# A change to a kernel

A Trainium2 kernel in raw Bass. Each change is traced through the code before it is run; then its result is given, and at the end why.

## The inputs

From the reference program:

~~~python
D_MODEL = 1024
BATCH = 1
SEQ = 256
DEPTH = 2
PLE_DIM = 256
D_FF = 2816
LN_EPS = 1e-5
DEEPNORM_ALPHA = (2 * DEPTH) ** 0.25
DEEPNORM_BETA = (8 * DEPTH) ** -0.25
MACARON_W = 0.5
RW_HEADS = 8
RW_HEAD = 64
RW_WIDTH = RW_HEADS * RW_HEAD
RW_DECAY_LORA = 64
RW_AAA_LORA = 64
RW_GATE_LORA = 160
RW_GN_EPS = 1e-5 * RW_HEAD
GLA_HEADS = 4
GLA_DK = 64
GLA_DV = 128
GLA_GATE_LORA = 16
GLA_GATE_NORM = 16.0
GLA_CHUNK = 64
GDN_HEADS = 4
GDN_DK = 128
GDN_DV = 128
GDN_CONV = 4
GDN_CHUNK = 64
HEAD_NORM_EPS = 1e-6
L2_EPS = 1e-6
N_BRANCH = 3
BRANCH_WIDTH = 512
RW_SPLITS = (RW_WIDTH, RW_WIDTH, RW_WIDTH, RW_DECAY_LORA, RW_AAA_LORA, RW_GATE_LORA)
GLA_SPLITS = (GLA_HEADS * GLA_DK, GLA_HEADS * GLA_DK, GLA_HEADS * GLA_DV, GLA_GATE_LORA, GLA_HEADS * GLA_DV)
GDN_QKV = GDN_HEADS * (2 * GDN_DK + GDN_DV)
GDN_SPLITS = (GDN_QKV, GDN_HEADS, GDN_HEADS, GDN_HEADS * GDN_DV)
RW_IN = sum(RW_SPLITS)
D_IN = sum(GROUP_SPLITS)
GRID_W = 64
CTX_LEN = 256
N_MIXERS = 2
def setup_inputs(seed=0):
    out = dict(first_inputs(seed))
    for name, value in second_inputs(seed + 1).items():
        if name != "x":
            out[name + "_2"] = value
    return out
def setup_inputs(seed=0):
    import zlib
    import numpy as np
    out = dict(_drawn_inputs(seed))
    spreads = {}
    factors = {'rw_w2': 8.0,
     'rw_a0': 8.0,
     'rw_a2': 3.638,
     'rw_k_k': 8.0,
     'rw_k_a': 8.0,
     'rw_r_k': 3.361,
     'rw_gn_g': 8.0,
     'rw_gn_b': 8.0,
     'gla_gk_w2': 8.0,
     'gla_norm_g': 8.0,
     'gdn_a_log': 3.57,
     'gdn_norm_g': 8.0,
     'ctx_2': 2.802,
     'norm_mix_w_2': 3.761,
     'attn_q_norm_2': 8.0,
     'attn_k_norm_2': 8.0,
     'hgrn_out_norm_2': 6.819,
     'norm_ffn_w_2': 3.311}
    for name, (base, spread) in spreads.items():
        noise = np.random.default_rng([zlib.crc32(name.encode()), seed]).standard_normal(out[name].shape)
        drawn = base * np.exp(spread * noise) if base else spread * noise
        out[name] = jnp.asarray(drawn.astype(out[name].dtype))
    for name, factor in factors.items():
        out[name] = (out[name] * factor).astype(out[name].dtype)
    return out
~~~

## The kernel

This version passes the check below. Parts that the changes do not touch are left out, as marked.

~~~python
from contextlib import ExitStack
import numpy as np
import concourse.bass as bass
from concourse import mybir
F32 = mybir.dt.float32
U32 = mybir.dt.uint32
ACT = mybir.ActivationFunctionType
ALU = mybir.AluOpType
AX = mybir.AxisListType
P = 128
D = 1024
KT = D // P
SEQ = 256
CTX = 256
DEPTH = 2
# ... lines 16 to 18 left out
ALPHA = (2 * DEPTH) ** 0.25
# ... lines 20 to 37 left out
    def due(self, sem, n=1):
        self.seen[sem.name] = self.seen.get(sem.name, 0) + n
        return self.seen[sem.name]
class Banks:
    def __init__(self, banks, filled, freed):
        self.banks, self.filled, self.freed = banks, filled, freed
        self.opened = self.taken = 0
    def next_free(self):
        return self.opened + 1
    def free_bank(self):
        self.opened += 1
        return self.banks[(self.opened - 1) % len(self.banks)]
# ... lines 50 to 82 left out
def two_blocks(nc, a, out):
    ctx = ExitStack()
    with ctx:
# ... lines 86 to 238 left out
        xT_dve_ready = sem("xT_dve_ready")
        xn_ready = sem("xn_ready")
        block_landed = [sem(f"block_landed{i}") for i in range(RING)]
        bank_all = ctx.enter_context(nc.psum_tensor("bank", [P, 8, 512], F32))
        psum = [bank_all[:, i] for i in range(8)]
        to_dve = Banks(psum[:4], dve_bank_filled, dve_bank_freed)
        to_act = Banks(psum[4:], act_bank_filled, act_bank_freed)
# ... lines 246 to 266 left out
        modp = sb("modp", [P, 304])
# ... lines 268 to 274 left out
        def at(off, *shape):
            n = int(np.prod(shape))
            assert off + n <= arena_cols, (off, shape, arena_cols)
# ... lines 278 to 292 left out
        def block_due(n):
            return 16 * sum(block_parts[n % RING:n + 1:RING])
        def sp_program(eng):
# ... lines 296 to 310 left out
            def ffn(w_gate, g0, w_up, u0, w_down, modulation=None, marks=(), streams=1):
                mine = []
                ffn_blocks.append(mine)
                for b in range(FT // 2):
                    mine.append(blocks[0])
                    load((0, 0, k_rows(w_gate, g0 + 256 * b, 256)), (0, 256, k_rows(w_up, u0 + 256 * b, 256)))
                    if b in marks:
                        modulation()
                for half in range(2 * streams):
                    for k0 in range(0, FT, 8):
                        mine.append(blocks[0])
                        load((0, 0, k_rows(w_down, 512 * (half % 2), 512)[:, k0:min(k0 + 8, FT)]))
# ... lines 323 to 325 left out
            first_loads(eng, load, wide, ffn)
            second_loads(load, wide, ffn)
            eng.wait_ge(result_ready, 2)
            eng.dma_start(out[0].rearrange("(t p) d -> p t d", p=P), xtok[:]).then_inc(result_stored, 16)
            eng.wait_ge(result_stored, 16)
        W = a["w_in"]
        RW0, GLA0, GDN0, GATE0 = 0, 1824, 3376, 5432
        def first_loads(eng, load, wide, ffn):
            ada = iter([(n // 12, n % 12 * 512) for n in range(DEPTH * 6 * D // 512)])
            homes = [0]
            def modulation(n):
                for _ in range(n):
                    l2, c0 = next(ada)
                    wide(a["ada_w_2"][l2], c0, 512)
            def modulation_at_home():
                l2, c0 = next(ada)
                if homes[0]:
                    eng.wait_ge(ada_used, homes[0])
                homes[0] += 1
                eng.dma_start(f_ada[:], k_rows(a["ada_w_2"][l2], c0, 512)).then_inc(ada_landed, 16)
            for l in range(DEPTH):
                ffn(a["ffn_w1"][l, 0], 0, a["ffn_w3"][l, 0], 0, a["ffn_w2"][l, 0], modulation_at_home, IN_FFN[0])
                modulation(IN_TRANSITION[l][0])
                load((0, 0, k_rows(W[l], 1536, 288)), (0, 288, k_rows(W[l], GLA0 + 1024, 16)),
                     (0, 304, k_rows(W[l], GDN0 + 1536, 8)))
                wide(W[l], 0, 1536)
                wide(W[l], GLA0, 1024)
                wide(W[l], GLA0 + 1040, 512)
                wide(W[l], GDN0, 1536)
                for n in range(3):
                    wide(W[l], GATE0 + 1024 * n, 1024)
                    if n == 2:
                        wide(W[l], GDN0 + 1544, 512)
                    load((None, 0, k_rows(a["w_branch"][l, n], 0, 1024)))
# ... lines 360 to 366 stand in the diff
        class Tensor(Side):
            def __init__(self, eng):
                super().__init__(eng)
                self.blocks = self.ada = self.ffns = 0
                self.to_release = 0
                self.landed = {}
            def mm(self, o, lhsT, rhs, start=True, stop=True):
                return self.e.matmul(o, lhsT, rhs, start=start, stop=stop, skip_group_check=True)
            def turn(self, o, x, n=P):
                return self.e.transpose(o, x, ident[0:n, 0:n])
            def release(self, mm):
                if self.to_release:
                    self.to_release -= 1
                    mm.then_inc(block_used, 1)
            def block(self, parts=1):
# ... lines 382 to 394 left out
        def pe_turn_x(pe, tts, banks):
            for tt, src in tts:
                pe.wait_ge(x_ready, pe.due(x_ready))
                for q in range(2):
                    pe.wait_ge(banks[q].freed, banks[q].next_free())
                    bank = banks[q].free_bank()
                    for k in range(4):
                        kt = 4 * q + k
                        mm = pe.turn(bank[:, k * P:(k + 1) * P], src[:, kt * P:(kt + 1) * P])
                        if k == 3:
                            mm.then_inc(banks[q].filled, 1)
        def pe_T(pe, blk, banks, c0, widths, T=SEQ, x=None):
            x = xT if x is None else x
            per = 512 // T
            for g in range(0, len(widths), per):
# ... lines 410 to 412 left out
                for j, w in enumerate(mine):
# ... lines 414 to 421 left out
        def pe_tok(pe, blk, banks, c0, w, lhs, tts=(0, 1), K=KT, start=True, last=True, opened=None):
            if opened is None:
                opened = []
                for _ in tts:
                    pe.wait_ge(banks.freed, banks.next_free())
                    opened.append(banks.free_bank())
            for tt, bank in zip(tts, opened):
                for k in range(K):
                    mm = pe.mm(bank[:, 0:w], lhs(k, tt), blk[:, k, c0:c0 + w], start and k == 0, last and k == K - 1)
                    if k == 0:
                        pe.release(mm)
                    if last and k == K - 1:
                        mm.then_inc(banks.filled, 1)
            return opened
# ... lines 436 to 439 left out
        class Ffn:
            def __init__(self, T, seq, S, x, c, s, T_, down):
# ... lines 442 to 448 left out
                self.kept, self.sum, self.u = at(down, 2, 256), at(down + 512, 2, 512), at(down + 1536, 256)
# ... lines 450 to 477 left out
        F_END = F_SUMS + 5376 + 6144
        f_ada = at(F_END, 8, 512)
        def before(f, what):
            return sum(what(x) for x in ffns[:f])
# ... lines 482 to 491 left out
        def pe_ffn7(pe, between, in_down=None):
# ... lines 493 to 535 left out
            for half in range(2 * w.streams):
                s, h = half // 2, 2 * passes_before(f) + half
                banks = psum[0:4] if half % 2 else psum[4:8]
                if half < 2:
                    ring_ = to_dve if half else to_act
                    pe.wait_ge(ring_.freed, ring_.next_free() + 3)
# ... lines 542 to 544 left out
                for j, (p0, p1) in enumerate(GROUPS):
# ... lines 546 to 641 left out
        def dve_ffn7(dve, apply, early_rows=None, in_down=None):
# ... lines 643 to 690 left out
            last = 2 * w.streams - 1
            for half in range(2 * w.streams):
                s, h = half // 2, 2 * passes_before(f) + half
                t0 = 11 + 3 * half
                more = half % 2 and half < last
# ... lines 696 to 701 left out
                if half < last:
# ... lines 703 to 716 left out
                add(w.sum[:, 0, 0:256], w.kept[:, 0], acc[2], down_taken)
# ... lines 718 to 720 left out
                add(w.sum[:, 1, 256:512], w.u, w.kept[:, 1])
                dve.wait_ge(down_products, 7 * h + 5)
                add(w.sum[:, 0, 256:512], w.sum[:, 1, 256:512], acc[3])
                apply(s, half % 2, 0, w.sum[:, 0].rearrange("p (a n) -> p a n", a=2), True)
                dve.wait_ge(down_products, 7 * h + 6)
                add(w.sum[:, 1, 0:256], w.u, acc[4])
                apply(s, half % 2, 1, w.sum[:, 1].rearrange("p (a n) -> p a n", a=2), False)
# ... lines 728 to 733 left out
                if half < last:
                    dve_T(dve, f, t0 + 4)
        def act_turn_x(act, tts):
            for tt, _ in tts:
# ... lines 738 to 808 left out
        def dve_layer_norm(dve, l, n, scale, gated=None, early=None):
            dve_residual_norm(dve, scale, gated, early)
            dve.wait_ge(ln_landed, dve.due(ln_landed, 32))
            if (l, n) != (DEPTH - 1, 3):
# ... lines 813 to 825 left out
        def act_std(act, n=2):
            for _ in range(n):
# ... lines 828 to 834 left out
        def act_ln_turn(act, l, n, tt, qs, between=None):
# ... lines 836 to 848 left out
        def ln_gb(l, n, kt):
            o = 32 * l + 8 * n + kt
            return ln_cols[:, o:o + 1], ln_cols[:, 64 + o:65 + o]
        def dve_ln_turn(dve, l, n, tt, q):
            dve.wait_ge(to_dve.filled, to_dve.next_filled())
            bank = to_dve.filled_bank()
            for k in range(4):
                g, b = ln_gb(l, n, 4 * q + k)
                ins = nc.vector.tensor_scalar(xT[:, 4 * q + k, tt * P:(tt + 1) * P], bank[:, k * P:(k + 1) * P], g, b,
                                              ALU.mult, ALU.add)
                done = to_dve.freed if k == 3 else dve_step
                ins.then_inc(done, dve.up(done))
                dve.wait_ge(done, dve.sent(done))
            dve.sem_inc(xT_dve_ready, dve.up(xT_dve_ready))
        def act_transition(act, l, n, early=None, middle=None):
            act_prepare_sqrt(act)
            if n != 3:
                act_std(act, 1)
            if early:
                early()
# ... lines 869 to 875 stand in the diff
            act.sem_inc(xT_ready, act.up(xT_ready))
            if n % 2:
                act.sem_inc(ffn_x_ready, act.up(ffn_x_ready))
            for _ in range(products - 1):
                act_ada_turn(act)
                act_ada_product(act)
            if products:
                act_ada_turn(act)
        def pe_transition(pe, l, n, early=None, middle=None):
            if early:
                early()
# ... lines 887 to 893 stand in the diff
            for _ in range(products - 1):
                pe_ada_turn(pe)
                pe_ada_product(pe)
            if products:
                pe_ada_turn(pe)
            pe.wait_ge(xT_dve_ready, pe.due(xT_dve_ready))
        X2 = [(0, xtok[:, 0]), (1, xtok[:, 1])]
        class Bump:
            def __init__(self, start):
                self.o = start
            def __call__(self, *shape):
                v = at(self.o, *shape)
                self.o += int(np.prod(shape))
                return v
        held = Bump(0)
# ... lines 909 to 930 left out
        def pool_mix(pool, l):
# ... lines 932 to 950 left out
            for j, n in enumerate(("rw_gn_g", "rw_gn_b")):
                by_parity = a[n][l:l + 1, :].rearrange("a (h r n) -> a h r n", r=2, n=64)
                for par, r_ in enumerate(CHUNKS):
                    e.dma_start(gnp[r_, j, 0:256].rearrange("p (h n) -> p h n", n=64),
                                by_parity[:, :, par].broadcast_to([C, 4, 64])).then_inc(mix_rows_landed, 16)
            for j, n in enumerate(("gla_norm_g", "gdn_norm_g")):
                e.dma_start(normg[:, j], a[n][l:l + 1, :].broadcast_to([P, P])).then_inc(mix_rows_landed, 16)
            for j, n in enumerate(("gdn_a_log", "gdn_dt_bias")):
# ... lines 959 to 992 left out
        assert m.o <= PREP_END
# ... lines 994 to 996 left out
        def pe_mix(pe, l):
# ... lines 998 to 1000 left out
            mm = pe.turn(bank[:, 0:P], rows[:])
# ... lines 1002 to 1006 left out
            for _ in range(3):
# ... lines 1008 to 1021 left out
            for tt in range(2):
                pe.wait_ge(to_act.freed, to_act.next_free())
                bank = to_act.free_bank()
                for c in range(2):
                    ct = slice(tt * P + 64 * c, tt * P + 64 * c + 64)
                    for lo, g2 in ((loT[:, 1, ct], g2a), (loT[0:32, 2, ct], g2b)):
                        for par, r_ in enumerate(CHUNKS):
# ... lines 1029 to 1041 left out
            pe_tok(pe, blk, to_act, 0, 512, x_lhs)
            pe.used()
            blk = pe.block()
            pe_tok(pe, blk, to_act, 0, 512, x_lhs)
# ... lines 1046 to 1051 left out
            for _ in range(3):
# ... lines 1053 to 1076 left out
        def pe_gates(pe, half):
            blk = pe.block()
            pe_tok(pe, blk, to_act, 0, 512, x_lhs)
            pe.used()
        def act_gate(act, half, tt, first=None, last=None):
# ... lines 1082 to 1090 left out
            if half == tt == 1 if last is None else last:
# ... lines 1092 to 1095 left out
        def pe_branch(pe, between=None, turn_last=False, by_parity=False):
            def turn(tt):
                pe.wait_ge(branch_ready, pe.due(branch_ready))
                pe.wait_ge(to_dve.freed, to_dve.next_free())
                bank = to_dve.free_bank()
                for k in range(4):
                    if by_parity:
                        for c in range(2):
                            o, i = k * P + 64 * c, 64 * (4 * c + k)
                            for r_ in CHUNKS:
                                mm = pe.mm(bank[r_, o:o + 64], br_tok[r_, tt, i:i + 64], ident[r_, r_])
                    else:
                        mm = pe.turn(bank[:, k * P:(k + 1) * P], br_tok[:, tt, k * P:(k + 1) * P])
                    if k == 3:
                        mm.then_inc(to_dve.filled, 1)
            def product(tt, half):
                pe_tok(pe, wide4, to_dve, half * 512, 512, lambda k, t: brT[:, k, t * P:(t + 1) * P], (tt,), K=4)
            turn(0)
# ... lines 1114 to 1117 left out
            if not turn_last:
                turn(1)
            product(0, 1)
            if turn_last:
                turn(1)
# ... lines 1123 to 1161 left out
        def pe_turn_merged(pe, tt):
            pe.wait_ge(merged_ready, pe.due(merged_ready))
            for q in range(2):
                pe.wait_ge(to_act.freed, to_act.next_free())
                bank = to_act.free_bank()
                for k in range(4):
                    kt = 4 * q + k
                    mm = pe.turn(bank[:, k * P:(k + 1) * P], merged[:, tt, kt * P:(kt + 1) * P])
                    if k == 3:
                        mm.then_inc(to_act.filled, 1)
        def pe_merged(pe):
            pe.wait_ge(xT_ready, pe.due(xT_ready))
            out_blocks = [pe.block()]
            pe_tok(pe, out_blocks[0], to_dve, 0, 512, x_lhs, (0,))
            pe_turn_merged(pe, 1)
            out_blocks.append(pe.block())
            pe_tok(pe, out_blocks[1], to_dve, 0, 512, x_lhs, (0,))
            pe.wait_ge(xT_ready, pe.due(xT_ready))
            for blk in out_blocks:
                pe_tok(pe, blk, to_dve, 0, 512, x_lhs, (1,))
# ... lines 1182 to 1192 left out
        def dve_mix(dve, l):
# ... lines 1194 to 1203 left out
            for n, mixer in enumerate((dve_rwkv, dve_gla, dve_gdn)):
# ... lines 1205 to 1306 left out
        def dve_rwkv(dve):
# ... lines 1308 to 1312 left out
            for gi, group in enumerate(groups):
# ... lines 1314 to 1329 left out
                for j, (dst, k, t, _) in enumerate(group):
# ... lines 1331 to 1409 left out
            for tt in range(2):
# ... lines 1411 to 1471 left out
                for j, op in enumerate((ALU.mult, ALU.add)):
# ... lines 1473 to 1585 left out
        def pe_rwkv(pe):
# ... lines 1587 to 1616 left out
            for tt in range(2):
# ... lines 1618 to 1621 left out
                for hp in range(4):
# ... lines 1623 to 1628 left out
                    for c in range(2):
                        ct = slice(tt * P + 64 * c, tt * P + 64 * c + 64)
                        for x, src in enumerate((k_T, bT)):
# ... lines 1632 to 1640 left out
                for c in range(2):
# ... lines 1642 to 1645 left out
                    def free_bank():
                        pe.wait_ge(to_dve.freed, to_dve.next_free())
                        return to_dve.free_bank()
                    def by_head(bank, terms, first, last):
                        for hp in range(4):
                            for i, (x, y) in enumerate(terms(hp)):
                                for r_ in CHUNKS:
                                    mm = pe.mm(bank[r_, hp * 64:(hp + 1) * 64], x[r_], y[r_],
                                               first and hp == i == 0, last)
# ... lines 1655 to 1703 left out
        gv_own = [[g(512) for _ in range(2)] for _ in range(2)]
        def act_gla(act):
            for tt in range(2):
                for c, r_ in enumerate(CHUNKS):
# ... lines 1708 to 1725 left out
            for l, h in enumerate(LEVELS):
# ... lines 1727 to 1733 left out
            for _ in range(2):
                act_head_std(act)
        def dve_gla(dve):
# ... lines 1737 to 1789 left out
            for l, h in enumerate(LEVELS):
                dve.wait_ge(decay_ready, dve.due(decay_ready))
                for i, (dst, src) in enumerate(((gQ, q), (gkF, k))):
# ... lines 1793 to 1850 left out
        def pe_gla(pe):
# ... lines 1852 to 1855 left out
            for tt in range(2):
                for hp in range(2):
                    o = tt * 256 + hp * P
                    mm = pe.turn(bank[:, o:o + P], gkend[:, hp * SEQ + tt * P:hp * SEQ + (tt + 1) * P])
# ... lines 1860 to 1863 left out
            def late_steps(l):
                first = sum(STEPS[:l])
# ... lines 1866 to 1874 left out
            for l in range(1 + len(LEVELS)):
# ... lines 1876 to 1882 left out
                for tt in range(2):
                    for hp in range(2):
                        for c, r_ in enumerate(CHUNKS):
                            o, t0 = (2 * tt + hp) * C, tt * P + c * C
                            for par, rows_ in enumerate(CHUNKS):
# ... lines 1888 to 2197 left out
        def pe_gdn(pe):
# ... lines 2199 to 2221 left out
            pe_tok(pe, gate_block, to_act, 0, 512, x_lhs, (0,))
# ... lines 2223 to 2230 left out
            for tt in range(2):
                toks = slice(tt * P, (tt + 1) * P)
                for t0 in (8, 4):
                    pe.wait_ge(to_dve.freed, to_dve.next_free())
                    bank = to_dve.free_bank()
                    for h in range(4):
                        mm = pe.turn(bank[:, h * P:(h + 1) * P], cv[:, t0 + h, toks])
# ... lines 2238 to 2241 left out
                for x, t0 in enumerate((4, 0)):
                    for h in range(4):
                        for c, r_ in enumerate(CHUNKS):
# ... lines 2245 to 2247 left out
            pe_tok(pe, gate_block, to_act, 0, 512, x_lhs, (1,))
# ... lines 2249 to 2301 left out
        def pe_ple_turn(pe):
# ... lines 2303 to 2305 left out
            for k in range(2):
                for tt in range(2):
                    o = k * SEQ + tt * P
                    mm = pe.turn(bank[:, o:o + P], p_tok[:, tt, k * P:(k + 1) * P])
                    if k and tt:
                        mm.then_inc(to_act.filled, 1)
        def pe_ple_projection(pe):
# ... lines 2313 to 2315 left out
            for half in range(2):
                pe_tok(pe, wide2, to_act, half * 512, 512, lambda k, tt: p_T[:, k, tt * P:(tt + 1) * P], K=2)
            pe.used()
        def pe_ple_gate(pe, between_tiles=None):
            pe.wait_ge(xT_ready, pe.due(xT_ready))
            blocks = [pe.block(), pe.block()]
            for tt in range(2):
                if tt and between_tiles:
                    between_tiles()
                for blk in blocks:
                    pe_tok(pe, blk, to_act, 0, 512, x_lhs, (tt,))
# ... lines 2327 to 2359 left out
                ins.then_inc(dve_step, dve.up(dve_step))
                dve.wait_ge(dve_step, dve.sent(dve_step))
                v.tensor_tensor(x, x, p_gate[:, half, tt], ALU.add).then_inc(dve_step, dve.up(dve_step))
                dve.wait_ge(dve_step, dve.sent(dve_step))
            return gated
        HID = FT * 512 + 1024
        xn = [at(HID, 2, D), at(F_END, 2, D)]
        MIX_W, FFN_W, ADA_B = 0, 16, 32
        mod = modp[:, 0:DEPTH * 96].rearrange("p (l a s) -> p l a s", l=DEPTH, s=2)
        Amod = modp[:, 208:272].rearrange("p (l w k s) -> p l w k s", l=DEPTH, w=2, k=KT)
        lbc = modp[:, 272:304]
        lb, omlb = lbc[:, 0:8], lbc[:, 8:16]
        stream_tok = (xtok, ctok)
        SH1, SC1, GT1, SH2, SC2, GT2 = range(6)
        ADA_BLOCKS = DEPTH * 6 * D // 512
# ... lines 2375 to 2382 stand in the diff
                pe.wait_ge(ada_landed, pe.due(ada_landed, 16))
                blk = f_ada
            else:
                blk = pe.block()
            pe.wait_ge(to_act.freed, to_act.next_free())
            bank = to_act.free_bank()
            for k in range(KT):
                for j in range(4):
                    mm = pe.mm(bank[32 * j:32 * j + 32, 0:P], c_wide[:, k], blk[:, k, j * P:(j + 1) * P],
                               k == 0, k == KT - 1)
                    if k == j == 0 and not home:
                        pe.release(mm)
                    if k == KT - 1 and j == 3:
                        mm.then_inc(to_act.filled, 1)
            if not home:
                pe.used()
        def pe_ada_turn(pe):
            pe.wait_ge(ada_rows_ready, pe.due(ada_rows_ready))
            pe.wait_ge(to_act.freed, to_act.next_free())
            bank = to_act.free_bank()
            pe.turn(bank[:, 0:P], ada_rows[:, pe.ada % 2]).then_inc(to_act.filled, 1)
            pe.ada += 1
        def ffn_ada(marks, product, turn):
            def between(b):
                if b - 1 in marks:
                    turn()
                if b in marks:
                    product()
            return between
        def act_ada_product(act, home=False):
            act.wait_ge(to_act.filled, to_act.next_filled())
            bank = to_act.filled_bank()
            act.e.copy(ada_rows[:, act.ada_rows % 2], bank[:, 0:P]).then_inc(to_act.freed, act.up(to_act.freed))
            act.wait_ge(to_act.freed, act.sent(to_act.freed))
            act.sem_inc(ada_rows_ready, act.up(ada_rows_ready))
            if home:
                act.sem_inc(ada_used, act.up(ada_used))
            act.ada_rows += 1
        def act_ada_turn(act):
            act.wait_ge(to_act.filled, to_act.next_filled())
            bank = to_act.filled_bank()
            n = act.ada
            ins = act.e.copy(modp[:, 8 * n:8 * n + 8].rearrange("p (j s) -> p j s", s=2),
                             bank[:, 0:P].rearrange("p (j m) -> p j m", j=4)[:, :, 0:2])
            ins.then_inc(to_act.freed, act.up(to_act.freed))
            act.wait_ge(to_act.freed, act.sent(to_act.freed))
            act.ada += 1
        def pe_turn_c(pe):
# ... lines 2431 to 2433 left out
            mm = pe.turn(bank[:, 0:16], rows[0:16, :], 16)
# ... lines 2435 to 2438 left out
            mm = pe.turn(bank[:, 0:P], ln_rows)
# ... lines 2440 to 2454 left out
        def act_first_loads(act):
# ... lines 2456 to 2458 left out
            for j, w in enumerate((a["ln_g"], a["ln_b"])):
                act.e.dma_start(ln_rows[64 * j:64 * j + 64, :], w.rearrange("l n (k p) -> (l n k) p", p=P)
                                ).then_inc(ln_rows_landed, 16)
        def pe_norm_mod(pe, streams, homes=None, shared=False):
            for s in streams:
                pe.wait_ge(xn_ready, pe.due(xn_ready, 2))
                for q in range(4):
                    ring_ = to_dve if shared and q % 2 else to_act
                    pe.wait_ge(ring_.freed, ring_.next_free())
                    bank = ring_.free_bank()
                    for j in range(2):
                        for tt in range(2):
                            kt = 2 * q + j
                            o = j * SEQ + tt * P
                            mm = pe.turn(bank[:, o:o + P], (homes or xn)[s][:, tt, kt * P:(kt + 1) * P])
                            if j and tt:
# ... lines 2475 to 2493 stand in the diff
        def act_norm_tiles(act, l, which, streams):
            act_prepare_sqrt(act)
            for s in streams:
                for tt in range(2):
                    act_std(act, 1)
                    t0 = s * SEQ + tt * P
                    for q in range(1 if (s, tt) == (streams[-1], 1) else 2):
                        act.wait_ge(to_act.filled, to_act.next_filled())
                        bank = to_act.filled_bank()
                        for j in range(4):
                            scale, shift = norm_cols(l, which, 4 * q + j, s)
                            ins = act.e.activation(xT[:, 4 * q + j, t0:t0 + P], bank[:, j * P:(j + 1) * P], ACT.Identity,
                                                   scale=scale, bias=shift)
                            done = to_act.freed if j == 3 else act_step
                            ins.then_inc(done, act.up(done))
                            act.wait_ge(done, act.sent(done))
            act.sem_inc(xT_ready, act.up(xT_ready))
        def dve_norm_last(dve, l, which, s):
# ... lines 2512 to 2521 left out
            dve.sem_inc(xT_dve_ready, dve.up(xT_dve_ready))
        def dve_norm_half(dve, l, which, s):
            for q in (1, 3):
                dve.wait_ge(to_dve.filled, to_dve.next_filled())
                bank = to_dve.filled_bank()
                for j in range(2):
                    kt = 2 * q + j
                    scale, shift = norm_cols(l, which, kt, s)
                    ins = nc.vector.tensor_scalar(xT[:, kt, s * SEQ:(s + 1) * SEQ], bank[:, j * SEQ:(j + 1) * SEQ],
# ... lines 2531 to 2534 left out
            dve.sem_inc(xT_dve_ready, dve.up(xT_dve_ready))
# ... lines 2536 to 2542 left out
        def act_norm_evict(act, l, which, streams, shared=False):
            for s in streams:
                for q in range(0, 4, 2 if shared else 1):
                    act.wait_ge(to_act.filled, to_act.next_filled())
                    bank = to_act.filled_bank()
                    for j in range(2):
                        kt = 2 * q + j
                        sh = mod[:, l, (SH1, SH2)[which] * KT + kt, s:s + 1]
                        ins = act.e.activation(xT[:, kt, s * SEQ:(s + 1) * SEQ], bank[:, j * SEQ:(j + 1) * SEQ],
                                               ACT.Identity, scale=Amod[:, l, which, kt, s:s + 1], bias=sh)
# ... lines 2553 to 2573 left out
        def dve_norm_tile(dve, s, tt, homes=None):
            dve_rstd(dve, 2 * s + tt)
            ins = nc.vector.tensor_scalar((homes or xn)[s][:, tt], stream_tok[s][:, tt], small[:, 4:5], None, ALU.mult)
            ins.then_inc(dve_step, dve.up(dve_step))
            dve.wait_ge(dve_step, dve.sent(dve_step))
            dve.sem_inc(xn_ready, dve.up(xn_ready))
# ... lines 2580 to 2590 left out
        def dve_gate_diagonals(dve, l, which, streams, diag):
            for i, (s, q) in enumerate(gate_groups(streams)):
# ... lines 2593 to 2634 left out
        def pe_gate_rows(pe, streams, diag, banks=to_dve):
# ... lines 2636 to 2655 left out
        def dve_gated_residual(dve, streams, tmp, early=None):
# ... lines 2657 to 2668 left out
        oT = t(8, 512)
# ... lines 2670 to 2673 left out
        qT = oT
# ... lines 2675 to 2683 left out
        def pe_attention(pe):
            pe.wait_ge(xT_ready, pe.due(xT_ready))
            blks = []
            for n in range(5):
                for b in range(3 if n < 4 else 0):
                    if n == 0:
                        blks.append(pe.block())
                    pe_tok(pe, blks[b], to_act, 0, 512 if b < 2 else 256, x_lhs, (QKV_ORDER[n],))
                if n == 3:
                    for _ in range(2):
# ... lines 2694 to 2701 left out
                for src, nq in ((qk_tok[:, QKV_ORDER[n - 1]], 2), (kk[:].rearrange("p a b -> p (a b)"), 1)):
                    for q in range(nq):
                        pe.wait_ge(to_act.freed, to_act.next_free())
                        bank = to_act.free_bank()
                        for k in range(4):
                            o = (4 * q + k) * P
                            mm = pe.turn(bank[:, k * P:(k + 1) * P], src[:, o:o + P])
# ... lines 2709 to 2712 left out
                if n == 3:
                    for tt in range(4):
                        pe_tok(pe, blks[2], to_act, 256, 256, x_lhs, (tt,))
# ... lines 2716 to 2720 left out
            def scores(u):
# ... lines 2722 to 2724 left out
                for q in (qt,) if s == 0 else range(2):
                    for par, r_ in enumerate(CHUNKS):
# ... lines 2727 to 2730 left out
            def turn_probs(u):
# ... lines 2732 to 2735 left out
                for par in range(2):
                    for k in range(4):
                        o = k * P if s == 0 else k % 2 * SEQ + k // 2 * P
                        mm = pe.turn(turn_pair[:, par, k * P:(k + 1) * P], Pb[:, u % 2, par, o:o + P])
                    mm.then_inc(probs_turned, 1)
            def weigh(u):
# ... lines 2742 to 2748 left out
                nk, w = (4, P) if s == 0 else (2, SEQ)
                for k in range(nk):
                    for par, r_ in enumerate(CHUNKS):
                        mm = pe.mm(bank[r_, qt * P:qt * P + w], av_tok[:, 2 * s + k, g_], PT[:, u % 4, par, k * w:(k + 1) * w],
                                   k == 0, k == nk - 1)
                if s or qt:
                    mm.then_inc(values_weighed, 1)
            for u in range(len(units) + 3):
                if u < len(units):
                    scores(u)
                if 2 <= u < len(units) + 2:
                    turn_probs(u - 2)
                if u >= 3:
                    weigh(u - 3)
# ... lines 2763 to 2770 stand in the diff
            return bank_all[:, 4 + 2 * (u % 2):6 + 2 * (u % 2)]
        turn_pair = bank_all[:, 2:4]
        def by_query(u, x):
            n = 2 if units_stream(u) == 0 else 4
            return x[:, 4 * (u % 2):4 * (u % 2) + n]
        def units_stream(u):
            return int(u >= 16)
        def probs(u, j):
            return Pb[:, u % 2, j] if units_stream(u) == 0 else Pb[:, u % 2, j // 2, j % 2 * SEQ:(j % 2 + 1) * SEQ]
        def act_attention(act):
            e = act.e
            for n in range(5):
                if n < 4:
                    tt = QKV_ORDER[n]
# ... lines 2785 to 2849 left out
        def dve_attention(dve):
# ... lines 2851 to 2937 left out
            def keep_o(n):
                dve.wait_ge(values_weighed, n + 1)
                ins = v.tensor_copy(oT[:, n % 8, n // 8 * SEQ:(n // 8 + 1) * SEQ], psum[n % 2][:, 0:SEQ])
# ... lines 2941 to 2996 left out
        def pe_hgrn(pe):
# ... lines 2998 to 3028 left out
            def late_unit(u):
                if u % 2 == 0:
                    late[0] = pe.block()
                pe_tok(pe, late[0], to_act, 0, 512, x_lhs, (u % 2,))
# ... lines 3033 to 3035 left out
            for _ in range(2):
                blk = pe.block()
                pe_tok(pe, blk, to_act, 0, 512, x_lhs, (2, 3))
# ... lines 3039 to 3041 left out
            for _ in range(2):
# ... lines 3043 to 3046 left out
            for l in range(1 + len(LEVELS)):
                late_unit(l)
                pe.wait_ge(level_ready, pe.due(level_ready))
                for tt in range(2):
                    pe.wait_ge(to_dve.freed, to_dve.next_free())
                    bank = to_dve.free_bank()
                    for h in range(KT):
                        for c, r_ in enumerate(CHUNKS):
# ... lines 3055 to 3102 left out
            def turn_readout(tt):
                pe.wait_ge(readout_ready, pe.due(readout_ready))
                for q in range(2):
                    pe.wait_ge(to_act.freed, to_act.next_free())
                    bank = to_act.free_bank()
                    for k in range(4):
                        kt = 4 * q + k
                        mm = pe.turn(bank[:, k * P:(k + 1) * P], ho[:, tt, kt * P:(kt + 1) * P])
                        if k == 3:
                            mm.then_inc(to_act.filled, 1)
            turn_readout(0)
            pe.wait_ge(xT_ready, pe.due(xT_ready))
            out_blocks = [pe.block()]
            pe_tok(pe, out_blocks[0], to_dve, 0, 512, x_lhs, (0,))
            turn_readout(1)
# ... lines 3118 to 3126 stand in the diff
                    pe.wait_ge(to_act.freed, to_act.next_free())
                    bank = to_act.free_bank()
                    for j in range(4):
                        o = (4 * b + j) * SEQ + tt * P
                        mm = pe.turn(bank[:, j * P:(j + 1) * P], src[:, o:o + P])
                        if j == 3:
                            mm.then_inc(to_act.filled, 1)
        def act_hgrn(act):
            e = act.e
            def evict(dst, f=None):
                act.wait_ge(to_act.filled, to_act.next_filled())
                bank = to_act.filled_bank()
                src = bank[:] if len(dst.shape) == 2 else bank[:].rearrange("p (a t) -> p a t", a=2)
                ins = e.activation(dst, src, f) if f else e.copy(dst, src)
                ins.then_inc(to_act.freed, act.up(to_act.freed))
# ... lines 3142 to 3194 left out
            for l, h in enumerate(LEVELS):
# ... lines 3196 to 3247 left out
        def dve_hgrn(dve):
# ... lines 3249 to 3315 left out
            for l, h in enumerate(LEVELS):
                for back in (1, 0):
                    dve.wait_ge(decay_ready, dve.due(decay_ready))
                    for i, (dst, src) in enumerate(((hQ, hq), (hK, hk[back]))):
# ... lines 3320 to 3382 left out
        def second_loads(load, wide, ffn):
            wide(a["attn_w_qkv_2"][0], 0, 1536)
            wide(a["attn_w_o_2"][0], 0, D)
            ffn(a["ffn_w_in_2"][0], 0, a["ffn_w_in_2"][0], D_FF, a["ffn_w_out_2"][0], streams=2)
# ... lines 3387 to 3390 left out
            ffn(a["ffn_w_in_2"][1], 0, a["ffn_w_in_2"][1], D_FF, a["ffn_w_out_2"][1])
        def pe_parameters(pe, j):
# ... lines 3393 to 3398 left out
            bank = to_act.free_bank()
            pe.turn(bank[:, 0:P], rows[:])
            mm = pe.turn(bank[:, P:P + 16], lb_rows[0:16, :], 16)
            mm.then_inc(to_act.filled, 1)
        def act_parameters(act):
            act.sem_inc(ada_ready, act.up(ada_ready))
            act.wait_ge(to_act.filled, to_act.next_filled())
            bank = to_act.filled_bank()
            act.e.copy(cols[:], bank[:, 0:P]).then_inc(act_step, act.up(act_step))
            act.wait_ge(act_step, act.sent(act_step))
            act.e.copy(lbc[:, 0:16], bank[:, P:P + 16]).then_inc(to_act.freed, act.up(to_act.freed))
            act.wait_ge(to_act.freed, act.sent(to_act.freed))
            act.sem_inc(parameter_cols_ready, act.up(parameter_cols_ready))
            act.wait_ge(lb_max_ready, act.due(lb_max_ready))
            act.e.activation(lbc[:, 0:16], lbc[:, 0:16], ACT.Exp).then_inc(lb_exp_ready, act.up(lb_exp_ready))
# ... lines 3414 to 3424 stand in the diff
            act_attention(act)
            act_norm_tiles(act, 0, 1, (0, 1))
            act.sem_inc(ffn_x_ready, act.up(ffn_x_ready))
            act_ffn7(act, gate_rows_at(lambda: act_gate_rows(act, (0, 1))), lambda half: act_first_stream(act, half),
                     lambda: act_norm_std(act, (0,)))
            act_norm_std(act, (1,))
            act_hgrn(act)
            act_norm_tiles(act, 1, 1, (0,))
            act.sem_inc(ffn_x_ready, act.up(ffn_x_ready))
            act_ffn7(act, gate_rows_at(lambda: act_gate_rows(act, (0,))))
            act_prepare_sqrt(act)
            act_std(act)
        def dve_parameters(dve):
            v = nc.vector
            dve.wait_ge(ada_ready, dve.due(ada_ready))
            dve.wait_ge(parameter_cols_ready, dve.due(parameter_cols_ready))
            for l in range(DEPTH):
# ... lines 3442 to 3444 left out
                for w_, (part, col) in enumerate(((SC1, MIX_W), (SC2, FFN_W))):
# ... lines 3446 to 3494 left out
        def pool_second_inputs(pool):
# ... lines 3496 to 3499 left out
            for l in range(DEPTH):
# ... lines 3501 to 3503 left out
                        ).then_inc(lb_rows_landed, 16)
            e.dma_start(ctok[:], a["ctx_2"][0].rearrange("(t p) d -> p t d", p=P)).then_inc(ctx_landed, 16)
        def second_pool(pool):
            e = pool.e
            pool.wait_ge(ln_used, pool.due(ln_used))
            for j, n in enumerate(("attn_q_norm_2", "attn_k_norm_2")):
                e.dma_start(qkn[:, j], a[n][0:1, :].broadcast_to([P, 64])).then_inc(qk_norm_landed, 16)
            pool.wait_ge(ln_cols_used, pool.due(ln_cols_used))
            e.dma_start(cst[:, LVL0:LVL0 + 3 * P], a["cst"][:, LVL0:LVL0 + 3 * P]).then_inc(lvl_landed, 16)
            pool.wait_ge(lnp_free, pool.due(lnp_free))
            e.dma_start(lnp[:, 1], a["hgrn_out_norm_2"][0:1, :].broadcast_to([P, D])).then_inc(out_norm_landed, 16)
            pool.wait_ge(out_norm_used, pool.due(out_norm_used))
            e.dma_start(lnp[:, 1], a["final_norm_w_2"].rearrange("(a n) -> a n", a=1).broadcast_to([P, D])
                        ).then_inc(final_norm_landed, 16)
        def first_pe(pe):
            pe_turn_x(pe, X2, (to_act, to_act))
            pe_turn_c(pe)
            pe.wait_ge(c_cols_ready, pe.due(c_cols_ready))
            ada = [ffn_ada(marks, lambda: pe_ada_product(pe, True), lambda: pe_ada_turn(pe)) for marks in IN_FFN]
            for l in range(DEPTH):
                last = l == DEPTH - 1
                pe_ffn7(pe, ada[0])
                pe_transition(pe, l, 0)
                pe_mix(pe, l)
                pe_transition(pe, l, 1)
                pe_ffn7(pe, ada[1], (lambda half, j: pe_parameters(pe, j)) if last else None)
                if last:
                    pe_transition(pe, l, 2, lambda: pe_ple_turn(pe), lambda: pe_ple_projection(pe))
                    pe_ple_gate(pe, lambda: pe_norm_mod(pe, (1,)))
                else:
                    pe_transition(pe, l, 2)
                    pe_ple_turn(pe)
                    pe_ple_projection(pe)
                    pe_ple_gate(pe)
                    pe_transition(pe, l, 3)
        def first_act(act):
            act_turn_x(act, X2)
            act.sem_inc(ffn_x_ready, act.up(ffn_x_ready))
            act_turn_c(act)
            ada = [ffn_ada(marks, lambda: act_ada_product(act, True), lambda: act_ada_turn(act)) for marks in IN_FFN]
            for l in range(DEPTH):
                last = l == DEPTH - 1
                act_ffn7(act, ada[0])
                act_transition(act, l, 0)
                act_mix(act, l)
                act_transition(act, l, 1)
                act_ffn7(act, ada[1], (lambda half: act_parameters(act)) if last else None)
                if last:
                    act_transition(act, l, 2, lambda: act_ple_turn(act), lambda: act_ple_projection(act))
                    act_norm_std(act, (1,))
                    act_ple_gate(act, lambda: act_norm_evict(act, 0, 0, (1,)))
                else:
                    act_transition(act, l, 2)
                    act_ple_turn(act)
                    act_ple_projection(act)
                    act_ple_gate(act)
                    act_transition(act, l, 3)
            act.sem_inc(ln_cols_used, act.up(ln_cols_used))
            act_prepare_sqrt(act)
            act_std(act, 1)
        def first_dve(dve):
# ... lines 3565 to 3568 left out
            for l in range(DEPTH):
                last = l == DEPTH - 1
# ... lines 3571 to 3578 left out
                if last:
# ... lines 3580 to 3582 left out
                dve_layer_norm(dve, l, 3, 1.0, dve_ple(dve), None if last else lambda: dve_T(dve, dve.ffns, 0))
                if last:
                    dve_ln_rows(dve, 1.0)
        def first_pool(pool):
            e = pool.e
            e.dma_start(cst[:], a["cst"]).then_inc(consts_landed, 16)
            def ln(l, n):
                for j, w in enumerate((a["ln_g"], a["ln_b"])):
                    e.dma_start(lnp[:, j], w[l, n:n + 1, :].broadcast_to([P, D])).then_inc(ln_landed, 16)
            for l in range(DEPTH):
# ... lines 3593 to 3596 left out
                for n in range(1, 4):
# ... lines 3598 to 3600 left out
                    if n == 2:
                        if l == DEPTH - 1:
# ... lines 3603 to 3605 left out
        def _(eng):
            sp_program(eng)
        @block.tensor
        def _(eng):
            pe_program(eng)
        @block.scalar
        def _(eng):
            act = Side(eng)
            act.gates = act.ada = act.ada_rows = act.ffns = 0
# ... lines 3615 to 3620 left out
        def _(eng):
# ... lines 3622 to 3628 left out
        def _(eng):
# ... lines 3630 to 3632 left out
NAMES = ["x", "p", "ln_g", "ln_b", "ffn_w1", "ffn_w3", "ffn_w2", "w_in", "rw_mu", "rw_w0", "rw_w2", "rw_a0", "rw_a2",
# ... lines 3634 to 3650 left out
~~~

## The check

Each version is built for the chip and then run in the instruction-level simulator with its race detector on. The run must end, and the outputs must be finite and agree with the reference within bounds. A version can fail by a data race, a semaphore race, a deadlock, NaN or inf, wrong values, a read of memory that it has not written, or a refusal by the build. The simulator fills memory that was never written with NaN and refuses most reads of bytes that still belong to an earlier tile.

## Change 1, to the kernel above

~~~diff
--- before.py
+++ after.py
@@ -360,7 +360,8 @@
                 wide(a["w_o"][l], 0, 1024)
                 modulation(IN_TRANSITION[l][1])
                 ffn(a["ffn_w1"][l, 1], 0, a["ffn_w3"][l, 1], 0, a["ffn_w2"][l, 1], modulation_at_home, IN_FFN[1])
-                modulation(IN_TRANSITION[l][2])
+                for _ in range(IN_TRANSITION[l][2]):
+                    modulation_at_home()
                 load((None, 0, k_rows(a["ple_w_proj"][l], 0, 1024)))
                 wide(a["ple_w_gate"][l], 0, 1024)
                 modulation(IN_TRANSITION[l][3])
@@ -869,7 +870,7 @@
             act_ln_turn(act, l, n, 0, (0, 1), lambda: act_std(act, 1))
             products = IN_TRANSITION[l][n]
             if products:
-                act_ada_product(act)
+                act_ada_product(act, n == 2)
             if middle:
                 middle()
             act_ln_turn(act, l, n, 1, (0,))
@@ -887,7 +888,7 @@
             pe_turn_x(pe, X2[:1], (to_act, to_act))
             products = IN_TRANSITION[l][n]
             if products:
-                pe_ada_product(pe)
+                pe_ada_product(pe, n == 2)
             if middle:
                 middle()
             pe_turn_x(pe, X2[1:], (to_act, to_dve))
@@ -2375,8 +2376,8 @@
         ada_rows = at(arena_cols - 2 * P, 2, P)
         ln_rows = at(arena_cols - 3 * P, P)
         lb_rows = at(arena_cols - 3 * P, P)
-        IN_TRANSITION = ((0, 0, 0, 0), (0, 0, 0, 0))
-        IN_FFN = ((2, 3, 5, 7, 8, 9), (2, 3, 5, 7, 8, 9))
+        IN_TRANSITION = ((2, 0, 1, 0), (2, 0, 1, 0))
+        IN_FFN = ((3, 5, 7, 8, 9), (3, 5, 7, 9))
         assert sum(sum(n) for n in IN_TRANSITION) + DEPTH * sum(len(m) for m in IN_FFN) == ADA_BLOCKS
         def pe_ada_product(pe, home=False):
             if home:
@@ -2475,19 +2476,18 @@
                                 mm.then_inc(ring_.filled, 1)
             if shared:
                 pe.wait_ge(xT_dve_ready, pe.due(xT_dve_ready))
-        def pe_norm_tiles(pe, streams):
-            for s in streams:
-                for tt in range(2):
-                    pe.wait_ge(xn_ready, pe.due(xn_ready))
-                    for q in range(2):
-                        ring_ = to_dve if (s, tt, q) == (streams[-1], 1, 1) else to_act
-                        pe.wait_ge(ring_.freed, ring_.next_free())
-                        bank = ring_.free_bank()
-                        for j in range(4):
-                            kt = 4 * q + j
-                            mm = pe.turn(bank[:, j * P:(j + 1) * P], xn[s][:, tt, kt * P:(kt + 1) * P])
-                        mm.then_inc(ring_.filled, 1)
-            pe.wait_ge(xT_dve_ready, pe.due(xT_dve_ready))
+        def pe_norm_tile(pe, s, tt, last=False):
+            pe.wait_ge(xn_ready, pe.due(xn_ready))
+            for q in range(2):
+                ring_ = to_dve if last and q else to_act
+                pe.wait_ge(ring_.freed, ring_.next_free())
+                bank = ring_.free_bank()
+                for j in range(4):
+                    kt = 4 * q + j
+                    mm = pe.turn(bank[:, j * P:(j + 1) * P], xn[s][:, tt, kt * P:(kt + 1) * P])
+                mm.then_inc(ring_.filled, 1)
+            if last:
+                pe.wait_ge(xT_dve_ready, pe.due(xT_dve_ready))
         def norm_cols(l, which, kt, s):
             k = (SH1, SH2)[which] * KT + kt
             return Amod[:, l, which, kt, s:s + 1], mod[:, l, k, s:s + 1]
@@ -2763,8 +2763,12 @@
             pe.wait_ge(oT_ready, pe.due(oT_ready))
             for half in range(2):
                 blk = pe.block()
-                pe_tok(pe, blk, to_dve, 0, 512, lambda k, tt: oT[:, k, tt * P:(tt + 1) * P], (0, 1, 2, 3))
+                for n in range(4):
+                    pe_tok(pe, blk, to_dve, 0, 512, lambda k, tt: oT[:, k, tt * P:(tt + 1) * P], (n,))
+                    if half and n:
+                        pe_norm_tile(pe, (n - 1) // 2, (n - 1) % 2)
                 pe.used()
+            pe_norm_tile(pe, 1, 1, True)
         def attention_units():
             return [(i, 0, qt) for i in range(8) for qt in range(2)] + [(i, 1, 0) for i in range(8)]
         def score_pair(u):
@@ -3118,9 +3122,10 @@
             out_blocks.append(pe.block())
             pe_tok(pe, out_blocks[1], to_dve, 0, 512, x_lhs, (0,))
             pe.wait_ge(xT_ready, pe.due(xT_ready))
-            for blk in out_blocks:
+            for n, blk in enumerate(out_blocks):
                 pe_tok(pe, blk, to_dve, 0, 512, x_lhs, (1,))
                 pe.used()
+                pe_norm_tile(pe, 0, n, bool(n))
         def pe_turn_heads(pe, src):
             for tt in range(2):
                 for b in range(2):
@@ -3414,11 +3419,9 @@
             act.wait_ge(lb_exp_ready, act.sent(lb_exp_ready))
         def second_pe(pe):
             pe_attention(pe)
-            pe_norm_tiles(pe, (0, 1))
             pe_ffn7(pe, gate_rows_at(lambda: pe_gate_rows(pe, (0, 1), diag, to_act)),
                     lambda half, j: pe_first_stream(pe, half, j))
             pe_hgrn(pe)
-            pe_norm_tiles(pe, (0,))
             pe_ffn7(pe, gate_rows_at(lambda: pe_gate_rows(pe, (0,), diag7, to_act)))
         def second_act(act):
             act_std(act)
~~~

### Trace

1. The hunks in order.
   - SP: the layer's third transition count now loads through `modulation_at_home` (`f_ada`, `ada_landed`, `ada_used`) instead of the weight ring.
   - ACT and PE transitions: the first product takes `home = (n == 2)`.
   - Constants: `IN_TRANSITION = ((2, 0, 1, 0), (2, 0, 1, 0))`, `IN_FFN = ((3, 5, 7, 8, 9), (3, 5, 7, 9))`. They decide when `modp` columns are written.
   - `pe_norm_tiles` becomes `pe_norm_tile(pe, s, tt, last)`: `xn_ready`, `to_act`, `to_dve`, `xT_dve_ready`.
   - Attention output: products are issued per token tile, with norm turns between them in half 1.
   - `pe_hgrn`: a norm turn follows each of the two last products.
   - `second_pe`: both `pe_norm_tiles` calls go.

2. Does the block count agree? The transitions give 3 + 3 = 6, and the FFNs give 2 × (5 + 4) = 18. The sum is 24, and `ADA_BLOCKS` = 2·6·1024/512 = 24. The assert holds.

3. Do SP and PE agree on home against ring? SP per layer loads 5 home blocks in the first FFN, 2 ring blocks by `modulation(IN_TRANSITION[l][0])`, 4 home blocks in the second FFN, then 1 home block. PE in transition 0 runs `pe_ada_product(pe, False)` and then one loop trip of `pe_ada_product(pe)`, both on the ring. In transition 2 it makes one product with home True, and the loop has 0 trips. The column order from the iterator `ada` is 0-4, 5-6, 7-10, 11 for layer 0 and 12-16, 17-18, 19-22, 23 for layer 1. The counter `act.ada` follows the same order. This closes.

4. Does the home handshake count correctly? Before home load h > 0, SP waits `ada_used >= h`. ACT increments once per home product, and 10 per layer give 20 in all. PE waits on `ada_landed` by a further 16 each time. At most one load is in flight, so one DMA cannot fill another's count. Closed.

5. Are products and turns paired? In the second FFN, b = 3, 5, 7, 9 make products and b = 4, 6, 8, 10 make turns; the loop has 11 trips, so the turn at b = 10 exists. In the first FFN, b = 8 does product 7's turn's successor: the turn of 7, then product 8; b = 9 turns 8 and makes 9; b = 10 turns 9. Transition 0 runs product, turn, product, turn on both engines, each step taking one `to_act` bank in the same order. Closed.

6. Could the home block at transition 2 collide with `xn[1] = at(F_END, 2, D)`, which shares columns with `f_ada`? In the last layer `act_norm_std(act, (1,))` comes after `act_transition(act, l, 2, ...)`, whose `act_ada_product` waits for PE's last read of `f_ada`. The DVE writer calls `dve_rstd(dve, 2 * s + tt)`, which by its name depends on that std, though its wait is left out. The addresses of the PLE buffers are left out too. No fault is visible here.

7. When must all modulation columns exist? In the last layer `pe_ffn7(pe, ada[1], ... pe_parameters)` and `act_ffn7(act, ada[1], (lambda half: act_parameters(act)) ...)` run parameters in the second FFN's down part. `act_parameters` begins with `act.sem_inc(ada_ready, ...)`. Before the change, all 24 blocks had been turned by b = 10 of that FFN, so the signal was true. Now block 23 is produced in `act_transition(act, l, 2)`, which ACT reaches only after that `act_ffn7`. So `ada_ready` is raised with 23 blocks written.

8. Which bytes are missing? `act_ada_turn` with n = 23 writes `modp[:, 184:192]`. Block 23 has l2 = 1 and c0 = 11·512 = 5632, the second half of `GT2` in layer 1. No printed line writes these columns earlier; `modp` is its own tensor `sb("modp", [P, 304])`.

9. Does the consumer touch them at that point? `dve_parameters` waits `ada_ready` and `parameter_cols_ready`, then runs `for l in range(DEPTH)`. The printed inner loop names only `SC1` and `SC2`, blocks 14-15 and 20-21 for layer 1, which are written. The three lines before it are left out. The layout speaks for them: `cols` is copied from a 128-column bank, `ADA_B = 32`, and 32 + 2·48 = 128, so it holds one bias column for each of the 48 (part, tile) columns of both layers, `GT2` included. Printed `act_norm_evict` reads shifts straight from `mod`, and `act_ada_turn` adds no bias, so the bias has to be added to `mod` in between. The wait on `ada_ready` is the point that guards it. An add over `mod[:, 1]` reads 184:192 unwritten.

10. Could that DVE work run later than block 23's turn? ACT stands in `act_parameters` at `act.wait_ge(lb_max_ready, ...)` before leaving the FFN. If the increment lies in the left-out body of `dve_parameters`, DVE has passed the `ada_ready` wait while ACT is still there, and it is fed only through that function's waits. ACT cannot yet have turned block 23. Even if the NaN there were overwritten later, columns 184:192 would come back without bias.

11. Attention's norm turns: PE makes half 1 products 0 and 1, then waits `xn_ready` for tile 0; after n = 2 comes tile 1, after n = 3 tile 2, and then tile 3 with `last`. `to_dve` order stays eight products then the last q = 1 turn, and the `to_act` order is unchanged. Progress needs DVE to normalise tile 0 before taking product n = 2; that DVE order is left out. No fault is printed.

12. HGRN: is `xT` rewritten under a product? `act_norm_tiles` for tile 0 writes tokens 0-127, while the remaining product reads tokens 128-255 through `x_lhs`. The tile 0 products were issued earlier, and the Trainium skill's tensor engine page states that MATMULs start and complete in program order, so `to_act.filled` covers them. Tile 1 is written after both of its products. Closed.

13. Weighing: rings, home counts and norm turns hold where printed. The fault met first is the early `ada_ready`: one modulation block is deferred past the parameter step of the last layer, so the bias add is expected to read `modp[:, 184:192]` before any write. The simulator holds NaN in those bytes. The exact add is in left-out lines, so some chance of a pass remains. The forecast is a read of never-written memory.

Verdict before the run: it reads memory that it has not written, or goes out of bounds (chance of passing: 30 in 100).

### Result

The version read memory that it had not written, or went out of bounds.

~~~text
RuntimeError: Attempt to read data for sbuf tensor modp (id: 19) accessed memory that's partially uninitialized
~~~

## Trying a fix

Step 7 found this fault: `modp`, partially uninitialized in the message, still lacks block 23, columns 184:192, when `ada_ready` is raised. The repair must turn that block earlier; the third layer 1 `IN_TRANSITION` product moves to that layer's first count, on the existing ring path.

~~~diff
--- before.py
+++ after.py
@@ -2377,5 +2377,5 @@
         ln_rows = at(arena_cols - 3 * P, P)
         lb_rows = at(arena_cols - 3 * P, P)
-        IN_TRANSITION = ((2, 0, 1, 0), (2, 0, 1, 0))
+        IN_TRANSITION = ((2, 0, 1, 0), (3, 0, 0, 0))
         IN_FFN = ((3, 5, 7, 8, 9), (3, 5, 7, 9))
         assert sum(sum(n) for n in IN_TRANSITION) + DEPTH * sum(len(m) for m in IN_FFN) == ADA_BLOCKS
~~~

The sum stays 24. Layer 1 now makes blocks 12-16, 17-19 and 20-23; the turn at b = 10 writes block 23 before `act_parameters` raises `ada_ready`. Home loads fall to 19 on SP, PE and ACT alike, and the weight ring gains one block, a shift that left-out code likely tolerates. The larger risk is hidden so far: the new norm turns in attention and HGRN rest on the left-out DVE order. Chance of passing: 77 in 100.

The patched version passed the check.

The pass confirms that block 23 was the only late one and that three ring products in layer 1's first transition are sound in the simulator; the patched version was not run on a chip. It cures the fault. It gives up the home load and product in layer 1's third transition, but keeps layer 0's. The norm turns passed together with the rest, so no run tested them alone. That the ring shift would be tolerated was a guess at left-out lines.

## Why change 1 failed

The rule comes from the given check: a version can fail by a read of memory that it has not written. A signal that declares a whole set ready has to follow the write of its last item. Before the change every `IN_TRANSITION` count was 0 and both `IN_FFN` lists ended at b = 9, so the turn at b = 10 of the last layer's second FFN wrote block 23, the last one, and preceded `act_parameters`.

A chip would likely be harmed too (not run): the step would work on stale columns, and the later turn would overwrite them with the product alone, since `act_ada_turn` adds no bias.

The trace in hindsight. The decisive steps are 7 and 8, and both hold. Recounted for the failing version: 6 + 18 = 24 blocks, 5 + 4 + 1 = 10 home blocks per layer, and c0 = 5632 for block 23.

Step 9's bias add and step 10's placement of the `lb_max_ready` increment were inferences over left-out lines. The result confirms a read of unwritten bytes, though not the instruction.

Step 11 left the DVE order open. The patched version keeps those norm turns, so its pass clears them in the simulator. For step 6 it clears layer 0's home block at transition 2; in the last layer, where the step saw the shared columns, the patched version has no such block, so that case stays untested by the pass.

To carry over. When work is moved between phases to fill gaps, a total-count assert is not enough: find the signal that declares the whole set ready and check that the last item, in the last layer, is still written before it.
